# A change to a kernel

A Trainium2 kernel in raw Bass. Each change is traced through the code before it is run; then its result is given, and at the end why.

## The inputs

From the reference program:

~~~python
D_MODEL = 1024
BATCH = 1
SEQ = 256
DEPTH = 2
HEAD_DIM = 64
ROPE_DIM = HEAD_DIM // 4
ROPE_THETA = 500000.0
NORM_EPS = 1e-6
NEG_INF = -1e30
FORCE_SCORE = 1e6
MOBA_HEADS = D_MODEL // (2 * HEAD_DIM)
MOBA_BLOCK = 256
MOBA_TOPK = 3
MOBA_QCHUNK = 32
DIFF_HEADS = D_MODEL // (4 * HEAD_DIM)
DIFF_VDIM = 2 * HEAD_DIM
DIFF_QCHUNK = 128
MOBA_W = MOBA_HEADS * HEAD_DIM
DIFF_QK_W = DIFF_HEADS * 2 * HEAD_DIM
DIFF_V_W = DIFF_HEADS * DIFF_VDIM
EVEN_IN = 3 * MOBA_W + 2 * DIFF_QK_W + DIFF_V_W
EVEN_MIX = MOBA_W + DIFF_V_W
NSA_HEADS = D_MODEL // HEAD_DIM
NSA_GROUP = 4
NSA_KV_HEADS = NSA_HEADS // NSA_GROUP
CMP_BLOCK = 32
CMP_STRIDE = 16
CMP_HIDDEN = 256
SLC_BLOCK = 64
SLC_TOPN = 16
WINDOW = 512
NSA_QCHUNK = 16
NSA_Q_W = NSA_HEADS * HEAD_DIM
NSA_KV_W = NSA_KV_HEADS * HEAD_DIM
ODD_IN = NSA_Q_W + 6 * NSA_KV_W + 3 * NSA_HEADS
ODD_MIX = NSA_Q_W
MOE_GROUPS = 4
MOE_PER_GROUP = 4
MOE_EXPERTS = MOE_GROUPS * MOE_PER_GROUP
MOE_TOPK = 2
MOE_FF = 256
DEPTH_2 = 1
def setup_inputs(seed=0):
    out = dict(first_inputs(seed))
    for name, value in second_inputs(seed + 1).items():
        if name != "x":
            out[name + "_2"] = value
    return out
def setup_inputs(seed=0):
    import zlib
    import numpy as np
    out = dict(_drawn_inputs(seed))
    spreads = {}
    factors = {'norm1_g': 8.0,
     'norm2_g': 3.541,
     'ev_lambda': 8.0,
     'ev_subln_g': 6.379,
     'od_cmp_pos': 5.244,
     'od_cmp_b1': 8.0,
     'od_cmp_b2': 27.39,
     'moe_bg': 6.619,
     'moe_be': 8.0,
     'b_mod_2': 3.979,
     'conv_b_2': 5.006,
     'd_skip_2': 5.72,
     'ssd_norm_w_2': 6.205,
     'forget_b_2': 25.776,
     'b_router_group_2': 18.442,
     'b_router_expert_2': 56.318,
     'ln2_b_2': 2.822}
    for name, (base, spread) in spreads.items():
        noise = np.random.default_rng([zlib.crc32(name.encode()), seed]).standard_normal(out[name].shape)
        drawn = base * np.exp(spread * noise) if base else spread * noise
        out[name] = jnp.asarray(drawn.astype(out[name].dtype))
    for name, factor in factors.items():
        out[name] = (out[name] * factor).astype(out[name].dtype)
    return out
~~~

## The kernel

This version passes the check below. Parts that the changes do not touch are left out, as marked.

~~~python
import math
from contextlib import ExitStack
import numpy as np
import concourse.bass as bass
from concourse import mybir
F32 = mybir.dt.float32
ALU = mybir.AluOpType
ACT = mybir.ActivationFunctionType
AX = mybir.AxisListType
P = 128
T = 256
TT = T // P
D = 1024
C = D // P
HD = 64
# ... lines 16 to 21 left out
LAMBDA_INIT = 0.8 - 0.6 * math.exp(0.0)
NSLOT = 6
SLOT = 4096
# ... lines 25 to 34 stand in the diff
    TILE[_name] = _n
    _n += _k
NTILES = _n
# ... lines 38 to 40 left out
for _moe in ("moe0", "moe1"):
# ... lines 42 to 46 left out
for _n in range(TILE["cmp"], TILE["cmp"] + 2):
    LOADS_PER_TILE[_n] = 1
LANDED = {}
_count = [0] * NSLOT
# ... lines 51 to 58 stand in the diff
TRANS_STAGES = [("h0", 4), ("qk0", 8), ("att0", 12), ("ob", 2), ("h1", 4),
                ("h2", 4), ("qkv1", 12), ("cmph", 1), ("att1", 48), ("h3", 4),
                ("h4", 4), ("xs", 4), ("btok", 1), ("gated", 4), ("qk2", 4), ("att2", 8),
# ... lines 62 to 67 left out
PROJ_STAGES = [("evin", 6, 1, 1), ("evout", 2, 0, 1), ("odin", 6, 1, 1), ("odout", 2, 0, 1),
               ("xbc", 4, 1, 1), ("z", 2, 1, 0), ("ssdo", 2, 1, 1),
               ("atto", 2, 1, 1), ("wo", 2, 0, 1)]
# ... lines 71 to 77 left out
SOFT = {"att0": 0, "att1": 8, "att2": 24}
OTB = {"att0": 0, "att1": 8, "att2": 16}
# ... lines 80 to 108 left out
def emit(nc, ctx, p, rope_dram, out):
# ... lines 110 to 113 left out
    hT = sb("hT", [P, C, T])
# ... lines 115 to 123 left out
    Pm = sb("Pm", [P, 2, 384])
# ... lines 125 to 127 left out
    ident = sb("ident", [P, P])
# ... lines 129 to 142 left out
    modc = sb("modc", [P, 18, C])
# ... lines 144 to 180 left out
    B = [ctx.enter_context(nc.psum_tensor(f"bank{i}", [P, 512], F32)) for i in range(8)]
    s = Semaphores(nc, ctx)
    for i in range(NSLOT):
        s[f"landed{i}"]
    landed = [s[f"landed{i}"] for i in range(NSLOT)]
    tile_used = s["tile_used"]
# ... lines 187 to 197 left out
    def proj_evacuated(eng, m):
        if PROJ_ACT[m]:
            eng.wait_ge(s["proj_act"], PROJ_ACT[m])
        if PROJ_DVE[m]:
# ... lines 202 to 209 stand in the diff
        g, steps = MOD_WORK[name]
        for n in steps:
            if t < n:
# ... lines 213 to 217 left out
    def mod_group_step(name, t, lag):
        if MOD_WORK[name] is None:
            return None
        g, steps = MOD_WORK[name]
# ... lines 222 to 230 left out
    def attention_items(stage_name):
        items = []
        u, k, o = SOFT[stage_name], TRANS[stage_name], OTB[stage_name]
        def pair_pv(vbuf, voff, ot, start, stop):
            def pv(pts):
                dst = [B[ot % 2][i * HD:(i + 1) * HD, 0:T] for i in range(2)]
                first = [(dst[i], vbuf[:, 0, voff[i]:voff[i] + HD], pts[i][:, 0:T], start, False) for i in range(2)]
# ... lines 238 to 339 left out
    def evacuate_p(eng, it, k, copy, done):
# ... lines 341 to 343 left out
        rows, width = (NCMP, T) if it["kind"] == "cmp" else (P, 384)
        copy(PT[0:rows, k % 2, 0:width], B[4 + k % 2][0:rows, 0:width]).then_inc(s[done], 1)
# ... lines 346 to 355 left out
    def _(sp):
        def slot_free(n):
            if isinstance(n, int):
                if n >= NSLOT:
                    sp.wait_ge(tile_used, n - NSLOT + 1)
            else:
                sp.wait_ge(tile_used, n - (NSLOT - 1))
        def load(n, slot, view, src, wait=True):
            if wait:
                slot_free(n)
            sp.dma_start(view, src).then_inc(landed[slot], 16)
        def kview(slot, width=512):
            return ring[slot][:].rearrange("p (c n) -> p c n", n=width)
        def columns(w, n0, col0, tiles):
            for j in range(tiles):
# ... lines 371 to 383 stand in the diff
            uv = wu.rearrange("e (c p) f -> e p c f", p=P)
            dv = wd.rearrange("(u e) (k p) d -> u p (e k) d", p=P, e=2)
            def pick(v, i):
                return v[i] if isinstance(i, int) else v[bass.ds(i, 1)].rearrange("o p c f -> (o p) c f")
            def inputs(u, n, slots):
                for j in range(2):
                    slot = slots[j]
                    slot_free(n + j)
                    kv = ring[slot][:].rearrange("p (g c f) -> p g c f", g=2, f=256)
                    sp.dma_start(kv[:, 0], pick(gv, 2 * u + j)).then_inc(landed[slot], 16)
                    sp.dma_start(kv[:, 1], pick(uv, 2 * u + j)).then_inc(landed[slot], 16)
            def down(u, n, slot):
                slot_free(n)
                sp.dma_start(kview(slot, D), pick(dv, u)).then_inc(landed[slot], 16)
            stream(n0, U, inputs, down)
        def moe_slices(wg, wu, wd):
            n = TILE["moe2"]
            for half in range(2):
                for w in (wg, wu):
                    wv = w.rearrange("e (c p) f -> c p e f", p=P)
                    for c in range(C):
                        load(n, n % NSLOT, kview(n % NSLOT, T), wv[c][:, :, T * half:T * (half + 1)])
                        n += 1
            wv = wd.rearrange("e (k p) m -> k p e m", p=P)
            for q in range(4):
                for k in range(4):
                    load(n, n % NSLOT, kview(n % NSLOT, T), wv[k][:, :, T * q:T * (q + 1)])
                    n += 1
        def stream(n0, U, inputs, down):
# ... lines 413 to 421 left out
            n = unit_tile(n0, u)
            inputs(u, n, [n % NSLOT, (n + 1) % NSLOT])
            down(u - 1, n + 2, (n + 2) % NSLOT)
            down(u, n + 3, (n + 3) % NSLOT)
        def moe_rest(name, wg, wu, wd):
            i, n_end = MOE[name]["idx"], TILE[name] + (48 if name == "moe2" else 24)
            F = wg.shape[-1]
# ... lines 429 to 432 left out
            over = overflows(sp, name)
            with sp.If(over > 0):
                sp.wait_ge(tile_used, n_end)
                with sp.Fori(0, 16) as e:
                    sp.wait_ge(s[f"rest_used{i}"], e + 1)
                    for slot, v, n in ((0, gv, C), (1, uv, C), (2, dv, nk)):
                        dst = ring[slot][:, 0:n * v.shape[-1]].rearrange("p (c f) -> p c f", c=n)
                        sp.dma_start(dst, v[bass.ds(e, 1)].rearrange("o p c f -> (o p) c f")).then_inc(
                            s[f"rest_landed{i}"], 16)
                sp.wait_ge(s[f"rest_used{i}"], 17)
        for tile, row, n, view in colrows:
            sp.dma_start(stage[row:row + n, tile, 0:P], view).then_inc(s["rows_loaded"], 16)
        columns(p["ada_w"][0], TILE["mod_a"], 0, 2)
        sp.dma_start(x[:], p["x"].rearrange("b (a q) d -> q (b a) d", q=P)).then_inc(s["x_loaded"], 16)
# ... lines 447 to 472 stand in the diff
        sp.wait_ge(s["result"], 1)
        sp.dma_start(out.rearrange("b (a p) d -> p (b a) d", p=P), x[:]).then_inc(s["stored"], 16)
        sp.wait_ge(s["stored"], 16)
    @block.gpsimd
    def _(pool):
        steps = [0]
        def step(ins):
            steps[0] += 1
            ins.then_inc(s["pool_step"], 1)
            pool.wait_ge(s["pool_step"], steps[0])
        g = nc.gpsimd
        step(g.memset(ident[:], 0.0))
        step(g.affine_select(out=ident[:], in_=ident[:], compare_op=ALU.not_equal, fill=1.0, base=0,
# ... lines 486 to 510 left out
        step(g.affine_select(out=cmp_live[:, 0:1], in_=cmp_live[:, 0:1], compare_op=ALU.is_ge, fill=0.0,
                             base=-31, pattern=[[0, 1]], channel_multiplier=1))
# ... lines 513 to 526 left out
        def power(dst, src):
            powers[0] += 1
            pool.wait_ge(s["var_ready"], powers[0])
            g.tensor_tensor(dst, src, nhalf[:, 0:src.shape[-1]], ALU.pow).then_inc(s["pow_done"], 1)
# ... lines 531 to 547 left out
    def _(act):
        a = nc.scalar
        def early(dst, src):
            act.dma_start(dst, src).then_inc(s["early_loads"], 16)
# ... lines 552 to 555 left out
        def small(dst, src):
            ndma[0] += 1
            act.dma_start(dst, src).then_inc(s["small_loads"], 16)
        def small_group(j):
# ... lines 560 to 569 left out
            elif j == 3:
                small(w48[:], p["od_w_in"][0].rearrange("(c q) n -> q c n", q=P)[:, :, 2560:2608])
                wv = p["w_in_2"][0].rearrange("(c q) n -> q c n", q=P)
                small(wdf[:, :, 0:16], wv[:, :, 3072:3088])
                small(wdf[:, :, 16:24], wv[:, :, 4624:4632])
# ... lines 575 to 587 left out
        def trans_out(name, op):
            for k in range(TRANS[name], TRANS_END[name]):
                if k % 2 == 0:
                    act.wait_ge(s["tr_ready"], k + 1)
# ... lines 592 to 598 stand in the diff
            if g >= 2 and g % 2:
                act.wait_ge(s["moe_added"], g // 2)
            elif g >= 2:
                act.wait_ge(s["proj_dve"], PROJ_DVE[PROJ["evout" if g == 2 else "odout"] + 1])
            a.copy(gate[:, 0:512], B[6][:])
            a.copy(gate[:, 512:1024], B[7][:]).then_inc(s["gate_rows"], 1)
# ... lines 605 to 611 stand in the diff
                    ins = a.activation(hT[:, c, :], bank[:, i * T:(i + 1) * T], ACT.Identity,
                                       bias=modc[:, shift, c:c + 1], scale=modc[:, scale, c:c + 1])
                return ins
            return op
        def chunks_to(dst, c0=0):
            def op(j, bank):
                return a.copy(dst[:, c0 + 2 * j:c0 + 2 * j + 2, :], bank[:])
# ... lines 619 to 623 left out
        def to_pb(j, b0, b1):
            return a.copy(pb[:, 0, 512 * j:512 * (j + 1)], b0[:])
        def attention(name):
            items = ITEMS[name]
            for t in range(len(items) + 3):
                if 0 <= t - 2 < len(items):
                    for k in items[t - 2]["tr"]:
                        if k % 2 == 0:
                            evacuate_p(act, items[t - 2], k, a.copy, "tr_act")
                G = mod_group_step(name, t, 0)
                if G is not None:
                    mod_out(G)
                if t < len(items) and items[t]["soft"] is not None:
# ... lines 637 to 639 left out
                    for q in range(2):
                        sl = slice(0, P) if q == 0 else slice(P, 384)
                        for i in range(2):
                            ins = a.activation(score[b][:, i, sl], score[b][:, i, sl], ACT.Exp, scale=-1.0,
                                               bias=nmx[:, b, q, i:i + 1], accum_out=rs[:, b, q, i:i + 1])
                    ins.then_inc(s["exp_done"], 1)
                if 0 <= t - 3 < len(items):
                    it = items[t - 3]
                    if it["evac"] is not None:
                        act.wait_ge(s["pv_done"], it["pvn"] + 1)
                        a.copy(it["evac"][0], it["evac"][1]).then_inc(s["ot_out"], 1)
                if name == "att2" and t < 4:
                    for tt in range(TT):
                        if tt:
                            tile_ready(act, TILE["gates"] + t)
                        else:
                            act.wait_ge(s["branch_ready"], t + 1)
                        dst = (pb[:, tt, 1024 + 512 * t:1536 + 512 * t] if t < 2
                               else satt[:, tt, 512 * (t - 2):512 * (t - 1)])
                        a.activation(dst, B[2 + tt][:], ACT.Sigmoid).then_inc(s["branch_out"], 1)
        def moe_act(name):
            d = MOE[name]
            n0, U, base, w = TILE[name], d["U"], d["unit"], d["width"]
            def silu(u, par):
                n = n0 if isinstance(u, int) and u == 0 else 3 * u + (n0 - 1)
                act.wait_ge(tile_used, n + 2)
                a.activation(silub[par][:, 0:256], B[4][:, 0:256], ACT.Silu).then_inc(s["silu_done"], 1)
            def outputs(u, par):
                for h in range(2):
                    if h == 0:
                        act.wait_ge(s["ye_ready"], u + (base + 1))
                    else:
                        act.wait_ge(tile_used, 3 * u + (n0 + (3 if isinstance(u, int) and u == U - 1 else 5)))
                    a.copy(ye[par][0:w, 512 * h:512 * (h + 1)], B[7][0:w, :]).then_inc(s["ye_out"], 1)
            def weights(u, par):
                act.wait_ge(s["swT_ready"], u + (base + 1))
                a.copy(swT[par][0:w, :], B[6][0:w, 0:T]).then_inc(s["swT_out"], 1)
# ... lines 677 to 692 left out
        def moe_rest_act(name):
# ... lines 694 to 696 left out
            with act.If(over > 0):
                for j in range(8):
                    act.wait_ge(s[f"rest_made{i}"], j + 1)
                    a.copy(combT[:, 2 * j:2 * j + 2, :], B[j % 4][:]).then_inc(s[f"rest_act{i}"], 1)
# ... lines 701 to 705 left out
        def wide_act():
            n0 = TILE["moe2"]
# ... lines 708 to 738 left out
            for b in range(5):
                act.wait_ge(s["wT_ready"], b + 1)
                a.copy(wT_pair[b], B[5 + b % 2][:]).then_inc(s["wT_out"], 1)
# ... lines 742 to 750 left out
            for q in range(4):
                if q >= 2:
                    act.wait_ge(s["wide_summed"], q - 1)
                for b in (0, 2, 4):
                    if b < 4:
                        act.wait_ge(s["wide_down"], 4 * q + b + 1)
                    else:
                        tile_ready(act, n0 + 32 + 4 * q + 3)
                    dst = out_wide[q % 2][:, 512 * b:512 * (b + 1)] if b < 4 else out_more[q % 2]
                    a.copy(dst, B[b][:]).then_inc(s["wide_out_act"], 1)
            moe_rest_act("moe2")
        mod_out(0)
        trans_out("h0", modulated(0, 0))
        for j in range(6):
            proj_out("evin", j, to_pb)
            small_group(j)
        trans_out("qk0", lambda j, bank: a.copy(A[:, 2 * j:2 * j + 2, :], bank[:]))
        act.wait_ge(s["lam_sums"], 1)
        a.activation(lam[:, 2:4], lam[:, 0:2], ACT.Exp).then_inc(s["lam_exp"], 1)
        attention("att0")
        gate_rows(0)
        trans_out("ob", lambda j, bank: a.activation(OT[:, 4 + 2 * j:6 + 2 * j, :], bank[:], ACT.Copy, scale=subc[:, 0:1]))
        gate_rows(1)
# ... lines 774 to 779 stand in the diff
        def odd_out(j, b0, b1):
            if j < 2:
                return a.copy(pb[:, 0, 512 * j:512 * (j + 1)], b0[:])
            return odd_kv(a.copy, j, 0, b0)
        for j in range(5):
            proj_out("odin", j, odd_out)
        act.wait_ge(s["tail_ready"], 1)
        m = PROJ["odin"] + 5
        a.activation(gts[:, 0, :], B[2 * (m % 2)][:, 0:48], ACT.Sigmoid)
        a.activation(gts[:, 1, :], B[2 * (m % 2) + 1][:, 0:48], ACT.Sigmoid).then_inc(s["proj_act"], 1)
        trans_out("qkv1", lambda j, bank: a.copy(A[:, 2 * j:2 * j + 2, :], bank[:]))
# ... lines 791 to 793 left out
        trans_out("cmph", lambda j, bank: a.copy(hidT_c, bank[:, 0:240]))
        act.wait_ge(s["kcmp_ready"], 1)
        a.activation(kcmpT[:], B[6][:, 0:60], ACT.Identity, bias=b2k[:, 0:1]).then_inc(s["kcmp_out"], 1)
        act.wait_ge(s["cscore_shifted"], 1)
        a.activation(pc, pc, ACT.Exp).then_inc(s["cscore_exp"], 1)
        attention("att1")
        gate_rows(2)
        gate_rows(3)
        act.wait_ge(s["proj_dve"], PROJ_DVE[PROJ["odout"] + 1])
        act.dma_start(rowp[:, 0, :], p["final_g"].partition_broadcast(P)).then_inc(s["rows_param"], 16)
# ... lines 804 to 809 stand in the diff
        act.wait_ge(s["dt_exp"], 1)
        a.activation(dts[:, 2], dts[:, 1], ACT.Ln, bias=1.0).then_inc(s["dt_ln"], 1)
        a.activation(cs[:, 3, 0:16], alog[:], ACT.Exp).then_inc(s["alog_exp"], 1)
        act.wait_ge(s["xT_padded"], 1)
        for j in range(4):
            proj_out("xbc", j, lambda j, b0, b1: a.copy(
# ... lines 816 to 819 left out
        a.copy(cs[:, 0, :], B[7][:, 0:32]).then_inc(s["cs_out"], 1)
# ... lines 821 to 829 left out
        trans_out("xs", lambda j, bank: a.copy(pb[:, j // 2, 512 * (j % 2):512 * (j % 2) + 512], bank[:]))
        trans_out("btok", lambda j, bank: a.copy(Btok, bank[:]))
        for g in range(4):
            act.wait_ge(s["state_ready"], g + 1)
            a.copy(stT[:, 256 * g:256 * (g + 1)], B[2 + g % 2][:, 0:256]).then_inc(s["state_out"], 1)
        act.wait_ge(s["xh_used"], 1)
        for q in range(8):
            act.wait_ge(s["seg_shifted"], q + 1)
            a.activation(mt[q % 2], mt[q % 2], ACT.Exp).then_inc(s["decay_done"], 1)
            if q < 6 and q % 2 == 0:
                act.wait_ge(s["qkv_ready"], q // 2 + 1)
                c0 = QKV_COL[q // 2]
                a.copy(pb[:, 0, c0:c0 + 512], B[4][:]).then_inc(s["qkv_act"], 1)
        def gated_out(j, bank):
            for i in range(2):
                c = 2 * j + i
# ... lines 846 to 851 stand in the diff
        act.dma_start(rowp[:, 1, :], p["ln1_b_2"][0].partition_broadcast(P)).then_inc(s["rows_param"], 16)
        for j in range(2):
            proj_out("ssdo", j, lambda j, b0, b1: a.copy(pb[:, 0, 2048 + 512 * j:2560 + 512 * j], b0[:]))
        trans_out("qk2", lambda j, bank: a.copy(A[:, 2 * j:2 * j + 2, :], bank[:]))
        attention("att2")
# ... lines 857 to 862 stand in the diff
        act.wait_ge(s["ln_scaled"], 1)
        routing_exp(act, "moe2")
        wide_act()
    @block.vector
    def _(dve):
        v = nc.vector
        steps = [0]
        def step(ins):
            steps[0] += 1
            ins.then_inc(s["dve_step"], 1)
            dve.wait_ge(s["dve_step"], steps[0])
# ... lines 874 to 878 left out
        def modulated(layer, kind):
            shift, scale = 6 * layer + kind, 6 * layer + kind + 1
            def op(j, bank):
                for i in range(2):
                    c = 2 * j + i
                    ins = v.tensor_scalar(hT[:, c, :], bank[:, i * T:(i + 1) * T], modc[:, scale, c:c + 1],
# ... lines 885 to 911 left out
        def normalise(dst, src, eps, center):
            scale_factor(src, eps, center)
            for tt in range(TT):
                if center:
                    ins = v.tensor_scalar(dst[:, tt, :], src[:, tt, :], mv[:, tt, 0:1], rstd[:, tt:tt + 1],
                                          ALU.subtract, ALU.mult)
                else:
                    ins = v.tensor_scalar(dst[:, tt, :], src[:, tt, :], rstd[:, tt:tt + 1], None, ALU.mult)
            return ins
        def mod_columns(G):
            layer, third = G // 3, G % 3
# ... lines 923 to 929 stand in the diff
                    gain = col("norm1_g" if third == 0 else "norm2_g", 8 * layer, C)
                    step(v.scalar_tensor_tensor(modc[:, kind, :], modc[:, kind, :], 1.0, gain, ALU.add, ALU.mult))
            else:
                part = {0: slice(2 * G + 1, 2 * G + 2), 1: slice(2 * G, 2 * G + 1), 2: slice(2 * G, 2 * G + 2)}[third]
                step(v.tensor_scalar(modc[:, part, :], modc[:, part, :], 1.0, None, ALU.add))
            v.memset(mark[:, 1:2], 0.0).then_inc(s["mod_ready"], 1)
        def attention(name):
            items = ITEMS[name]
            for t in range(len(items) + 3):
# ... lines 939 to 981 left out
                G = mod_group_step(name, t, 2)
                if G is not None:
                    mod_columns(G)
        def residual(name, gate, alpha=None):
            layer = ("evout", "odout", "wo").index(name)
            dve.wait_ge(s["gate_rows"], 2 * layer + 1)
# ... lines 988 to 1060 left out
        def experts(name, gate):
            d = MOE[name]
            i, n0, U, base, w, n = d["idx"], TILE[name], d["U"], d["unit"], d["width"], d["slots"]
# ... lines 1064 to 1111 left out
            dve.wait_ge(s["gate_rows"], 2 * i + 2)
# ... lines 1113 to 1212 left out
        def wide_experts(gate):
            n0 = TILE["moe2"]
# ... lines 1215 to 1254 left out
            dve.wait_ge(s["gate_rows"], 6)
# ... lines 1256 to 1298 left out
        for j in range(6):
            proj_out("evin", j, to_pb)
# ... lines 1301 to 1304 left out
        attention("att0")
# ... lines 1306 to 1319 left out
        residual("evout", gate1)
        normalise(pb[:, :, 0:D], x[:], RMS_EPS, False).then_inc(s["xn_ready"], 1)
        trans_out("h1", modulated(0, 3))
# ... lines 1323 to 1328 stand in the diff
                return v.tensor_copy(pb[:, 1, 512 * j:512 * (j + 1)], b1[:])
            return odd_kv(v.tensor_copy, j, 1, b1)
        for j in range(5):
            proj_out("odin", j, odd_out)
# ... lines 1333 to 1348 left out
        for kv in range(2):
            tile_ready(dve, TILE["cmp"] + kv)
# ... lines 1351 to 1374 left out
        attention("att1")
        residual("odout", gate1)
        normalise(pb[:, :, 0:D], x[:], RMS_EPS, False).then_inc(s["xn_ready"], 1)
        trans_out("h3", modulated(1, 3))
        routing("moe1")
        experts("moe1", gate2)
# ... lines 1381 to 1386 stand in the diff
            ins = v.tensor_tensor(dts[:, 0, tt, :], B[6][:, 32 * tt:32 * tt + 24], bdf[:], ALU.add)
        step(ins)
# ... lines 1389 to 1400 left out
        for j in range(4):
            proj_out("xbc", j, lambda j, b0, b1: v.tensor_copy(
                xT[:, 4 * j + 2:4 * j + 4, 3:259], b1[:].rearrange("p (c t) -> p c t", t=T)))
        proj_evacuated(dve, PROJ["xbc"] + 3)
# ... lines 1405 to 1430 left out
        for q in range(9):
# ... lines 1432 to 1458 left out
            if q < 6 and q % 2 == 1:
                tile_ready(dve, TILE["qkv"] + q // 2)
# ... lines 1461 to 1463 left out
        dve.wait_ge(s["proj_act"], PROJ_ACT[PROJ["z"] + 1])
        for tt, silu_z in enumerate((gate1, gate2)):
# ... lines 1466 to 1471 stand in the diff
                ins = v.tensor_scalar(OT[:, c, :], bank[:, i * T:(i + 1) * T], col("ssd_norm_w_2", c), None,
                                      ALU.mult)
            return ins
        trans_out("gated", gated_out)
        for j in range(2):
            proj_out("ssdo", j, lambda j, b0, b1: v.tensor_copy(pb[:, 1, 2048 + 512 * j:2560 + 512 * j], b1[:]))
        trans_out("qk2", lambda j, bank: v.tensor_copy(A[:, 2 * j:2 * j + 2, :], bank[:]))
        attention("att2")
        for j in range(2):
            proj_out("atto", j, to_pb, n=TILE["atto"])
        proj_evacuated(dve, PROJ["atto"] + 1)
        dve.wait_ge(s["branch_out"], 8)
        mg = pb[:, :, D:2 * D]
# ... lines 1485 to 1490 stand in the diff
        v.memset(mark[:, 1:2], 0.0).then_inc(s["ln_scaled"], 1)
        normalise(pb[:, :, 0:D], x[:], LN_EPS, True).then_inc(s["xn_ready"], 1)
        trans_out("h5", modulated(2, 3))
        routing("moe2")
# ... lines 1495 to 1499 left out
    def _(pe):
        mm = nc.tensor.matmul
        def transposes(name, sources):
            for k in range(TRANS[name], TRANS_END[name]):
                if k >= 2:
                    trans_evacuated(pe, k - 2)
                for dst, src in sources(k - TRANS[name], B[4 + k % 2]):
                    n = src.shape[0]
                    ins = nc.tensor.transpose(dst, src, ident[0:n, 0:n])
# ... lines 1509 to 1514 left out
        def landed_tile(n):
            pe.wait_ge(landed[n % NSLOT], LANDED[n])
            return ring[n % NSLOT][:].rearrange("p (c n) -> p c n", n=512)
# ... lines 1518 to 1520 left out
        def project(name, tiles, lhs):
            for j in range(tiles):
# ... lines 1523 to 1530 left out
                ins.then_inc(tile_used, 1)
        def mod_tile(G, k, chunks=range(C)):
            if k == 0 and chunks[0] == 0 and G:
                pe.wait_ge(s["mod_raw_out"], G)
            w = landed_tile(MOD_TILE[G] + k)
# ... lines 1536 to 1542 stand in the diff
                ins.then_inc(tile_used, 1)
        def mod_turn(G):
            pe.wait_ge(s["mod_raw_out"], G + 1)
# ... lines 1546 to 1553 stand in the diff
                pe.wait_ge(s["gate_rows"], g)
            for b in range(C):
                ins = mm(B[6 + b // 4][:, (b % 4) * P:(b % 4 + 1) * P],
                         modc[:, 6 * (g // 2) + (5 if g % 2 else 2), b:b + 1].broadcast_to([P, P]), ident[:],
                         start=True, stop=True)
            ins.then_inc(s["gate_spread"], 1)
        def attention(name):
            items = ITEMS[name]
            for t in range(len(items) + 2):
# ... lines 1563 to 1590 left out
                G = mod_group_step(name, t, 1)
# ... lines 1592 to 1595 left out
                if name == "att2" and t < 4:
                    w = landed_tile(TILE["gates"] + t)
                    for tt in range(TT):
# ... lines 1599 to 1603 left out
                        ins.then_inc(tile_used if tt else s["branch_ready"], 1)
                if 0 <= t - 1 < len(items):
                    it = items[t - 1]
                    for i, k in enumerate(it["tr"]):
                        bank = B[4 + k % 2]
                        trans_evacuated(pe, k - 2)
                        if it["kind"] == "cmp":
                            pe.wait_ge(s["pc_ready"], 1)
                            for tt in range(TT):
                                n0 = (16 * tt + it["h"] + i) * NCMP
# ... lines 1614 to 1639 left out
        def experts(name, hname):
            d = MOE[name]
            i, n0, U = d["idx"], TILE[name], d["U"]
# ... lines 1643 to 1645 left out
            def landed_at(n_static, turn):
                slot = n_static % NSLOT
                if isinstance(turn, int):
                    pe.wait_ge(landed[slot], LANDED[n_static + 6 * turn])
                else:
                    per = LANDED[n_static + 6] - LANDED[n_static]
                    pe.wait_ge(landed[slot], turn * per + LANDED[n_static])
                return ring[slot][:]
            def inputs(n_tile, turn, u, par, first_unit=False):
# ... lines 1655 to 1658 left out
                wv = [landed_at(n_tile + b, turn).rearrange("p (g c f) -> p g c f", g=2, f=256) for b in range(2)]
                for c in range(C):
                    for b in range(2):
                        ins = mm(B[4][n * b:n * (b + 1), :], h3[:, c, n * b:n * (b + 1)], wv[b][:, :, c, :],
                                 start=c == 0, stop=c == C - 1)
                        if c == C - 1:
                            ins.then_inc(tile_used, 1)
# ... lines 1666 to 1685 left out
            def down(n_tile, turn, u, par, h):
# ... lines 1687 to 1697 left out
                ins.then_inc(tile_used if h else s["ye_ready"], 1)
# ... lines 1699 to 1752 left out
        def moe_rest_pe(name):
            i, large = MOE[name]["idx"], name == "moe2"
            over = overflows(pe, name)
            with pe.If(over > 0):
# ... lines 1757 to 1770 left out
                F = 512 if large else 256
                with pe.Fori(0, 16) as e:
                    pe.wait_ge(s[f"rest_landed{i}"], 48 * e + 48)
                    for slot in range(2):
                        wv = ring[slot][:, 0:C * F].rearrange("p (c f) -> p c f", f=F)
# ... lines 1776 to 1792 left out
        def wide_experts():
            n0 = TILE["moe2"]
# ... lines 1795 to 1811 left out
            def slice_of(n):
                pe.wait_ge(landed[n % NSLOT], LANDED[n])
                return ring[n % NSLOT][:].rearrange("p (e f) -> p e f", f=T)
            def inputs(p, c, ids):
# ... lines 1816 to 1837 left out
                ins.then_inc(tile_used, 1)
# ... lines 1839 to 1868 left out
            def down(q, k, ids):
# ... lines 1870 to 1897 left out
                ins.then_inc(tile_used, 1)
# ... lines 1899 to 1945 left out
            moe_rest_pe("moe2")
        pe.wait_ge(s["constants"], 1)
        pe.wait_ge(s["rows_loaded"], 16 * len(colrows))
        for t in range(3):
            rows = (P, P, 57)[t]
# ... lines 1951 to 1959 stand in the diff
        stage_transposed(pe, "h0")
        project("evin", 6, hT)
# ... lines 1962 to 1964 left out
        proj_evacuated(pe, PROJ["evin"] + 5)
        attention("att0")
        gate_spread(0)
        pe.wait_ge(s["ob_ready"], 1)
# ... lines 1969 to 1981 stand in the diff
        stage_transposed(pe, "h2")
        project("odin", 5, hT)
        m = PROJ["odin"] + 5
        bank_pair_free(m)
        for tt in range(TT):
            for c in range(C):
                ins = mm(B[2 * (m % 2) + tt][:, 0:48], hT[:, c, tt * P:(tt + 1) * P], w48[:, c, :],
# ... lines 1989 to 1991 left out
        proj_evacuated(pe, PROJ["odin"] + 5)
        transposes("qkv1", from_tokens(pb))
        for kv in range(2):
            n = TILE["cmp"] + kv
            pe.wait_ge(landed[n % NSLOT], LANDED[n])
            pe.wait_ge(s["blocks_ready"], kv + 1)
            w = ring[n % NSLOT][:].rearrange("p (c f) -> p c f", f=256)
# ... lines 1999 to 2001 left out
            ins.then_inc(tile_used, 1)
# ... lines 2003 to 2018 left out
        for tt in range(TT):
            for h in range(16):
                rows = slice((h % 2) * HD, (h % 2 + 1) * HD)
                slot = 8 * tt + h // 2
                ins = mm(B[6 + h % 2][:, slot * NCMP:(slot + 1) * NCMP],
                         A[rows, h // 2, tt * P:(tt + 1) * P], kcmpT[rows, (h // 4) * NCMP:(h // 4 + 1) * NCMP],
                         start=True, stop=True)
        ins.then_inc(s["cscore_ready"], 1)
        pe.wait_ge(s["cscore_out"], 1)
# ... lines 2028 to 2040 stand in the diff
        stage_transposed(pe, "h4")
        for tt in range(TT):
            for c in range(C):
                ins = mm(B[6][:, 32 * tt:32 * tt + 24], hT[:, c, tt * P:(tt + 1) * P], wdf[:, c, :],
                         start=c == 0, stop=c == C - 1)
        ins.then_inc(s["dt_ready"], 1)
        for j in range(4):
            m = PROJ["xbc"] + j
            w = landed_tile(TILE["xbc"] + j)
            if j >= 2:
                bank_pair_free(m)
            for a in range(4):
                for c in range(C):
                    ins = mm(B[2 * (m % 2) + a // 2][:, (a % 2) * T:(a % 2 + 1) * T], w[:, c, a * P:(a + 1) * P],
                             hT[:, c, :], start=c == 0, stop=c == C - 1)
            ins.then_inc(tile_used, 1)
# ... lines 2057 to 2063 left out
        project("z", 2, hT)
# ... lines 2065 to 2079 left out
        for q in range(9):
# ... lines 2081 to 2091 left out
            if q < 6:
                if q >= 2:
                    pe.wait_ge(s["qkv_act"] if q % 2 == 0 else s["qkv_dve"], q // 2)
                w = landed_tile(TILE["qkv"] + q // 2)
                for c in range(C):
                    ins = mm(B[4 + q % 2][:], hT[:, c, (q % 2) * P:(q % 2 + 1) * P], w[:, c, :],
                             start=c == 0, stop=c == C - 1)
                ins.then_inc(tile_used if q % 2 else s["qkv_ready"], 1)
            if q >= 1:
# ... lines 2101 to 2108 left out
                pe.wait_ge(s["m_ready"], r0 + 1)
                for r in range(4):
                    h = 4 * g + r
# ... lines 2112 to 2117 stand in the diff
        stage_transposed(pe, "gated")
        project("ssdo", 2, OT)
        pe.wait_ge(s["qkv_act"], 3)
# ... lines 2121 to 2123 left out
        for j in range(2):
            proj_evacuated(pe, PROJ["ssdo"] + j)
        attention("att2")
# ... lines 2127 to 2129 left out
        n = TILE["atto"]
        pe.wait_ge(landed[n % NSLOT], LANDED[n])
        w = ring[n % NSLOT][:].rearrange("p (c n) -> p c n", n=D)
        for j in range(2):
            m = PROJ["atto"] + j
            for tt in range(TT):
                for c in range(4):
# ... lines 2137 to 2142 stand in the diff
        project("wo", 2, OT)
        gate_spread(5)
        pe.wait_ge(s["gate_rows"], 6)
# ... lines 2146 to 2148 left out
_NAMES = ("x c norm1_g norm2_g final_g ada_w ada_b ev_w_in ev_w_out ev_lambda ev_subln_g od_w_in od_w_out "
          "od_cmp_pos od_cmp_w1 od_cmp_b1 od_cmp_w2 od_cmp_b2 moe_wg moe_bg moe_we moe_be moe_w_gate moe_w_up "
          "moe_w_down c_2 w_mod_2 b_mod_2 w_in_2 conv_w_2 conv_b_2 dt_bias_2 a_log_2 d_skip_2 ssd_norm_w_2 "
# ... lines 2152 to 2175 left out
~~~

## The check

Each version is built for the chip and then run in the instruction-level simulator with its race detector on. The run must end, and the outputs must be finite and agree with the reference within bounds. A version can fail by a data race, a semaphore race, a deadlock, NaN or inf, wrong values, a read of memory that it has not written, or a refusal by the build. The simulator fills memory that was never written with NaN and refuses most reads of bytes that still belong to an earlier tile. The race detector takes semaphore waits and drains, with what follows from them, as order. Queue order serves between TensorE's matmuls and transposes, except in the row-tile case below; on another engine it does not order a compute instruction's write after an earlier compute instruction's read, whatever the distance. It also counts as data races, when nothing orders them, two engines on one PSUM bank and 32-partition quadrant, reads included; two matmuls from different row tiles of one tiling mode into one bank and quadrant; and two Pool instructions in which different Q7 cores both read or both write the same 16 partitions, the cores being counted from each operand's start partition. A wait on an engine's compute instruction covers its earlier compute instructions. Most reads of SBUF or PSUM bytes last written under another tensor's name are refused, padding included.

## Change 1, to the kernel above

~~~diff
--- before.py
+++ after.py
@@ -25,10 +25,10 @@
 NEARLY, NSMALL = 3, 25
 NCMP = (T - 32) // 16 + 1
 GELU = ACT.Gelu_apprx_tanh
-PHASES = [("mod_a", 4), ("evin", 6), ("mod_b", 12), ("evout", 2), ("moe0", 24),
-          ("odin", 5), ("cmp", 2), ("mod_c", 20), ("odout", 2), ("moe1", 24),
-          ("xbc", 4), ("z", 2), ("qkv", 3), ("ssdo", 2), ("gates", 4), ("atto", 1),
-          ("wo", 2), ("moe2", 48)]
+PHASES = [("mod_a", 4), ("evin", 6), ("mod_b", 8), ("evout", 2), ("moe0", 24), ("mod_h2", 4),
+          ("odin", 5), ("cmp", 2), ("mod_c", 8), ("odout", 2), ("moe1", 24), ("mod_h4", 4),
+          ("xbc", 4), ("z", 2), ("qkv", 3), ("mod_gated", 4), ("ssdo", 2), ("gates", 4), ("atto", 1),
+          ("mod_merged", 4), ("wo", 2), ("moe2", 48)]
 TILE = {}
 _n = 0
 for _name, _k in PHASES:
@@ -51,8 +51,10 @@
 for _n in range(NTILES):
     _count[_n % NSLOT] += 16 * LOADS_PER_TILE[_n]
     LANDED[_n] = _count[_n % NSLOT]
-MOD_TILE = ([TILE["mod_a"]] + [TILE["mod_b"] + 4 * _g for _g in range(3)]
-            + [TILE["mod_c"] + 4 * _g for _g in range(5)])
+MOD_TILE = [TILE["mod_a"], TILE["mod_b"], TILE["mod_b"] + 4, TILE["mod_h2"], TILE["mod_c"], TILE["mod_c"] + 4,
+            TILE["mod_h4"], TILE["mod_gated"], TILE["mod_merged"]]
+MOD_RAW_BANK = [2, 2, 2, 7, 2, 2, 7, 7, 7]
+MOD_TURN_BANK = [3, 3, 3, 6, 3, 3, 6, 6, 6]
 TRANS = {}
 def unit_tile(base, u):
     return base + (3 * u - 1 if u else 0)
@@ -202,8 +204,11 @@
             eng.wait_ge(s["proj_dve"], PROJ_DVE[m])
     def tile_ready(eng, n):
         eng.wait_ge(tile_used, n + 1)
-    mod_raw = [hT[:, 2 * b:2 * b + 2, :].rearrange("p a t -> p (a t)") for b in range(2)]
-    MOD_WORK = {"att0": (1, (3, 3, 2)), "att1": (4, (5, 5, 5, 5, 4)), "att2": None}
+    def mod_raw(G):
+        if MOD_RAW_BANK[G] == 7:
+            return Pm[:].rearrange("p a b -> p (a b)")[:, 0:512]
+        return hT[:, 2 * (G % 2):2 * (G % 2) + 2, :].rearrange("p a t -> p (a t)")
+    MOD_WORK = {"att0": (1, (4, 4)), "att1": (4, (12, 12)), "att2": None}
     def mod_chunk_steps(name, t):
         if MOD_WORK[name] is None:
             return []
@@ -371,13 +376,6 @@
                 n = n0 + j
                 load(n, n % NSLOT, kview(n % NSLOT),
                      w.rearrange("(c p) n -> p c n", p=P)[:, :, col0 + 512 * j:col0 + 512 * (j + 1)])
-        def ada(n0, w):
-            wv = w.rearrange("(c p) n -> p c n", p=P)
-            with sp.Fori(0, 2) as i:
-                for j in range(6):
-                    slot = (n0 + j) % NSLOT
-                    sp.wait_ge(tile_used, 6 * i + (n0 + j - NSLOT + 1))
-                    sp.dma_start(kview(slot), wv[:, :, bass.ds(3072 * i + 512 * j, 512)]).then_inc(landed[slot], 16)
         def moe_small(name, wg, wu, wd):
             n0, U = TILE[name], 8
             gv = wg.rearrange("e (c p) f -> e p c f", p=P)
@@ -447,26 +445,28 @@
         columns(p["ada_w"][0], TILE["mod_a"] + 2, 1024, 2)
         columns(p["ev_w_in"][0], TILE["evin"], 0, 6)
         columns(p["ada_w"][0], TILE["mod_b"], 2048, 8)
-        columns(p["ada_w"][1], TILE["mod_b"] + 8, 0, 4)
         columns(p["ev_w_out"][0], TILE["evout"], 0, 2)
         moe_small("moe0", p["moe_w_gate"][0], p["moe_w_up"][0], p["moe_w_down"][0])
         moe_rest("moe0", p["moe_w_gate"][0], p["moe_w_up"][0], p["moe_w_down"][0])
+        columns(p["ada_w"][1], TILE["mod_h2"], 0, 4)
         columns(p["od_w_in"][0], TILE["odin"], 0, 5)
         for j in range(2):
             n = TILE["cmp"] + j
             load(n, n % NSLOT, kview(n % NSLOT, 256), p["od_cmp_w1"][0, j].rearrange("(r p) f -> p r f", p=P))
         columns(p["ada_w"][1], TILE["mod_c"], 2048, 8)
-        ada(TILE["mod_c"] + 8, p["w_mod_2"][0])
         columns(p["od_w_out"][0], TILE["odout"], 0, 2)
         moe_small("moe1", p["moe_w_gate"][1], p["moe_w_up"][1], p["moe_w_down"][1])
         moe_rest("moe1", p["moe_w_gate"][1], p["moe_w_up"][1], p["moe_w_down"][1])
+        columns(p["w_mod_2"][0], TILE["mod_h4"], 0, 4)
         columns(p["w_in_2"][0], TILE["xbc"], 1024, 4)
         columns(p["w_in_2"][0], TILE["z"], 0, 2)
         columns(p["w_in_2"][0], TILE["qkv"], 3088, 3)
+        columns(p["w_mod_2"][0], TILE["mod_gated"], 2048, 4)
         columns(p["w_ssd_o_2"][0], TILE["ssdo"], 0, 2)
         columns(p["w_in_2"][0], TILE["gates"], 4632, 4)
         n = TILE["atto"]
         load(n, n % NSLOT, kview(n % NSLOT, D), p["w_att_o_2"][0].rearrange("(c p) n -> p c n", p=P))
+        columns(p["w_mod_2"][0], TILE["mod_merged"], 4096, 4)
         columns(p["w_o_2"][0], TILE["wo"], 0, 2)
         moe_slices(p["w_gate_2"][0], p["w_up_2"][0], p["w_down_2"][0])
         moe_rest("moe2", p["w_gate_2"][0], p["w_up_2"][0], p["w_down_2"][0])
@@ -592,7 +592,7 @@
                     op(k - TRANS[name], B[4]).then_inc(s["tr_act"], 1)
         def mod_out(G):
             tile_ready(act, MOD_TILE[G] + 3)
-            a.copy(mod_raw[G % 2], B[2][:]).then_inc(s["mod_raw_out"], 1)
+            a.copy(mod_raw(G), B[MOD_RAW_BANK[G]][:]).then_inc(s["mod_raw_out"], 1)
         def gate_rows(g):
             act.wait_ge(s["gate_spread"], g + 1)
             gate = gate2 if g % 2 else gate1
@@ -605,7 +605,7 @@
         def modulated(layer, kind):
             shift, scale = 6 * layer + kind, 6 * layer + kind + 1
             def op(j, bank):
-                if j == 0:
+                if j < 2:
                     act.wait_ge(s["mod_ready"], 3 * layer + (3 if kind else 1))
                 for i in range(2):
                     c = 2 * j + i
@@ -774,6 +774,7 @@
         trans_out("h1", modulated(0, 3))
         routing_exp(act, "moe0")
         moe_act("moe0")
+        mod_out(3)
         act.wait_ge(s["moe_added"], 1)
         act.dma_start(b1c, p["od_cmp_b1"][0].partition_broadcast(60)).then_inc(s["b1_loaded"], 16)
         trans_out("h2", modulated(1, 0))
@@ -804,6 +805,7 @@
         trans_out("h3", modulated(1, 3))
         routing_exp(act, "moe1")
         moe_act("moe1")
+        mod_out(6)
         trans_out("h4", modulated(2, 0))
         act.wait_ge(s["dt_abs"], 1)
         a.activation(dts[:, 1], dts[:, 1], ACT.Exp).then_inc(s["dt_exp"], 1)
@@ -846,6 +848,7 @@
                 ins = a.activation(OT[:, c, :], bank[:, i * T:(i + 1) * T], ACT.Copy,
                                    scale=col("ssd_norm_w_2", c))
             return ins
+        mod_out(7)
         trans_out("gated", gated_out)
         act.wait_ge(s["final_scaled"], 1)
         act.dma_start(rowp[:, 0, :], p["ln1_g_2"][0].partition_broadcast(P)).then_inc(s["rows_param"], 16)
@@ -857,6 +860,7 @@
         gate_rows(4)
         for j in range(2):
             proj_out("atto", j, to_pb, n=TILE["atto"])
+        mod_out(8)
         trans_out("merged", lambda j, bank: a.copy(OT[:, 2 * j:2 * j + 2, :], bank[:]))
         gate_rows(5)
         trans_out("h5", modulated(2, 3))
@@ -923,7 +927,7 @@
             dst = modc[:, 2 * G:2 * G + 2, :].rearrange("p a b -> p (a b)")
             dve.wait_ge(s["mod_turned"], G + 1)
             bias = col("ada_b", 48 * layer + 16 * third, 16) if layer < 2 else col("b_mod_2", 16 * third, 16)
-            step(v.tensor_tensor(dst, B[3][:].rearrange("p (b r) -> p b r", r=32)[:, :, 0], bias, ALU.add))
+            step(v.tensor_tensor(dst, B[MOD_TURN_BANK[G]][:].rearrange("p (b r) -> p b r", r=32)[:, :, 0], bias, ALU.add))
             if layer < 2:
                 if third != 1:
                     kind = 2 * G + (1 if third == 0 else 0)
@@ -1323,6 +1327,7 @@
         routing("moe0")
         experts("moe0", gate2)
         normalise(pb[:, :, 0:D], x[:], RMS_EPS, False).then_inc(s["xn_ready"], 1)
+        mod_columns(3)
         trans_out("h2", modulated(1, 0))
         def odd_out(j, b0, b1):
             if j < 2:
@@ -1381,6 +1386,7 @@
         normalise_gain(1, RMS_EPS, False)
         v.memset(mark[:, 1:2], 0.0).then_inc(s["final_scaled"], 1)
         normalise(pb[:, :, 0:D], x[:], LN_EPS, True).then_inc(s["xn_ready"], 1)
+        mod_columns(6)
         trans_out("h4", modulated(2, 0))
         dve.wait_ge(s["dt_ready"], 1)
         for tt in range(TT):
@@ -1466,6 +1472,7 @@
             ins = v.tensor_tensor(yv[:, tt], yv[:, tt], silu_z[:], ALU.mult)
         step(ins)
         normalise(yv, yv, LN_EPS, False).then_inc(s["gated_ready"], 1)
+        mod_columns(7)
         def gated_out(j, bank):
             for i in range(2):
                 c = 2 * j + i
@@ -1485,6 +1492,7 @@
         v.tensor_tensor(mg, mg, pb[:, :, 2 * D:3 * D], ALU.mult)
         step(v.tensor_tensor(satt, satt, pb[:, :, 0:D], ALU.mult))
         v.tensor_tensor(mg, mg, satt, ALU.add).then_inc(s["merged_ready"], 1)
+        mod_columns(8)
         trans_out("merged", lambda j, bank: v.tensor_copy(OT[:, 2 * j:2 * j + 2, :], bank[:]))
         residual("wo", gate1, ALPHA)
         normalise_gain(3, LN_EPS, True)
@@ -1536,7 +1544,7 @@
             c0 = C if G >= 6 else 0
             for c in chunks:
                 for q in range(4):
-                    ins = mm(B[2][32 * q:32 * (q + 1), k * P:(k + 1) * P],
+                    ins = mm(B[MOD_RAW_BANK[G]][32 * q:32 * (q + 1), k * P:(k + 1) * P],
                              cact[:, c0 + c:c0 + c + 1].broadcast_to([P, 32]), w[:, c, q * P:(q + 1) * P],
                              start=c == 0, stop=c == C - 1)
             if chunks[-1] == C - 1:
@@ -1546,8 +1554,13 @@
             if G:
                 pe.wait_ge(s["mod_ready"], G)
             for k in range(4):
-                ins = nc.tensor.transpose(B[3][:, k * P:(k + 1) * P], mod_raw[G % 2][:, k * P:(k + 1) * P], ident[:])
+                ins = nc.tensor.transpose(B[MOD_TURN_BANK[G]][:, k * P:(k + 1) * P],
+                                          mod_raw(G)[:, k * P:(k + 1) * P], ident[:])
             ins.then_inc(s["mod_turned"], 1)
+        def mod_group(G):
+            for k in range(4):
+                mod_tile(G, k)
+            mod_turn(G)
         def gate_spread(g):
             pe.wait_ge(s["mod_ready"], 3 * (g // 2) + (3 if g % 2 else 2))
             if g % 2:
@@ -1951,9 +1964,7 @@
             nc.tensor.transpose(B[4 + t][:, 0:rows], stage[0:rows, t, 0:P],
                                 ident[0:rows, 0:rows]).then_inc(s["cols_transposed"], 1)
         pe.wait_ge(s["cact_ready"], 1)
-        for k in range(4):
-            mod_tile(0, k)
-        mod_turn(0)
+        mod_group(0)
         pe.wait_ge(s["xn_ready"], 1)
         xn = pb[:, :, 0:D]
         transposes("h0", from_tokens(xn))
@@ -1969,13 +1980,14 @@
         transposes("ob", from_tokens(pb))
         stage_transposed(pe, "ob")
         pe.wait_ge(s["ot_out"], 8)
-        pe.wait_ge(s["mod_ready"], 4)
+        pe.wait_ge(s["mod_ready"], 3)
         project("evout", 2, OT)
         gate_spread(1)
         pe.wait_ge(s["gate_rows"], 2)
         pe.wait_ge(s["xn_ready"], 2)
         transposes("h1", from_tokens(xn))
         experts("moe0", "h1")
+        mod_group(3)
         pe.wait_ge(s["moe_added"], 1)
         pe.wait_ge(s["xn_ready"], 3)
         transposes("h2", from_tokens(xn))
@@ -2028,13 +2040,14 @@
         attention("att1")
         gate_spread(2)
         pe.wait_ge(s["ot_out"], 16)
-        pe.wait_ge(s["mod_ready"], 9)
+        pe.wait_ge(s["mod_ready"], 6)
         project("odout", 2, OT)
         gate_spread(3)
         pe.wait_ge(s["gate_rows"], 4)
         pe.wait_ge(s["xn_ready"], 4)
         transposes("h3", from_tokens(xn))
         experts("moe1", "h3")
+        mod_group(6)
         pe.wait_ge(s["moe_added"], 2)
         pe.wait_ge(s["xn_ready"], 5)
         transposes("h4", from_tokens(xn))
@@ -2112,6 +2125,7 @@
                     ins = mm(bank[:, r * HD:(r + 1) * HD], mt[r0 % 2][:, r * P:(r + 1) * P],
                              pb[:, tt, D + h * HD:D + (h + 1) * HD], start=True, stop=True)
                 ins.then_inc(s["y_ready"], 1)
+        mod_group(7)
         pe.wait_ge(s["y_out"], 8)
         pe.wait_ge(s["gated_ready"], 1)
         transposes("gated", from_tokens(pb, lambda c: 2 * D + P * c))
@@ -2137,6 +2151,8 @@
                     ins = mm(B[2 * (m % 2) + tt][:], OT[:, c, tt * P:(tt + 1) * P],
                              w[:, c, 512 * j:512 * (j + 1)], start=c == 0, stop=c == 3)
         ins.then_inc(tile_used, 1)
+        pe.wait_ge(s["gate_rows"], 5)
+        mod_group(8)
         pe.wait_ge(s["merged_ready"], 1)
         transposes("merged", from_tokens(pb, lambda c: D + P * c))
         stage_transposed(pe, "merged")
~~~

### Trace

1. The hunks, in order.
- `PHASES`: `mod_b` 12 to 8 tiles, `mod_c` 20 to 8; four new phases of 4 tiles (`mod_h2`, `mod_h4`, `mod_gated`, `mod_merged`).
- `MOD_TILE` is relisted. Groups 3, 6, 7, 8 use raw bank 7 and turn bank 6.
- `mod_raw(G)` is 512 columns of `Pm` for those groups, `hT` otherwise. `MOD_WORK` keeps groups 1, 2 in att0 and 4, 5 in att1.
- SP: `ada` is removed; four `columns` calls are placed at the new phases.
- ACT: `mod_out` takes the bank from the table; `j == 0` becomes `j < 2`; `mod_out(3)`, `(6)`, `(7)`, `(8)` are added.
- DVE: `mod_columns` reads `B[MOD_TURN_BANK[G]]`; four calls are added.
- PE: banks from the tables, new `mod_group`, `mod_ready` waits 4 to 3 and 9 to 6, four calls added, and `gate_rows` 5 before group 8.

2. Tile numbers. New `TILE`: mod_a 0, evin 4, mod_b 10, evout 18, moe0 20, mod_h2 44, odin 48, cmp 53, mod_c 55, odout 63, moe1 65, mod_h4 89, xbc 93, z 97, qkv 99, mod_gated 102, ssdo 106, gates 108, atto 112, mod_merged 113, wo 117, moe2 119, end 167. The old sum was also 167. PE order is `experts("moe0")`, group 3, odin, and so on through atto, group 8, wo. This equals the SP order, so `tile_used` counts in step. Columns: group 6 takes 0 to 2047, group 7 2048 to 4095, group 8 4096 to 6143, the same 6144 columns that `ada` streamed. Each `load` waits in `slot_free`, replacing the wait that went with `ada`.

3. Are the ring slots safe beside `moe_rest`? Tile 44 goes to slot 2 after `tile_used >= 39`. On the overflow branch SP first passes `sp.wait_ge(s[f"rest_used{i}"], 17)`, which closes reuse of slots 0 to 2. `landed_at` uses `per = LANDED[n_static + 6] - LANDED[n_static]`; some of its callers are left out, and the slot is computed from `n_static % NSLOT`, which follows the shift from 24 to 20.

4. Shapes. `Pm` is `[P, 2, 384]`, 768 columns flat, so `[:, 0:512]` is in range. `mod_out` writes all 512 columns under the name `Pm` before `mod_turn` reads them, ordered by `pe.wait_ge(s["mod_raw_out"], G + 1)`. ScalarE reads PSUM and writes SBUF; the transpose reads SBUF and writes PSUM. Both are legal.

5. `mod_ready` counts. After att0 the count is 3 (groups 0, 1, 2), after `mod_columns(3)` 4, after att1 6, then 7, 8, 9. `modulated(1, 0)` waits for 4, `(1, 3)` for 6, `(2, 0)` for 7, `(2, 3)` for 9; each producer precedes. `gate_spread(4)` waits for `3*2 + 2 = 8`. Its call is left out; `gate_rows(4)` stands after att2, later than group 7. `gate_spread(5)` waits for 9 and follows group 8. With `j < 2` ACT waits at its first transpose whichever parity `k` has. No cycle appears among these waits. The step schedule for `(4, 4)` and `(12, 12)` is computed in lines left out.

6. Group 8, bank 7. The last earlier reader is `a.copy(gate[:, 512:1024], B[7][:])` in `gate_rows(4)`, which raises `gate_rows` to 5. `pe.wait_ge(s["gate_rows"], 5)` covers it and the read of `B[6]` before it. `gate_spread(5)` then rewrites banks 6 and 7; its wait for `mod_ready` 9 follows the stepped read of `B[6]` in `mod_columns(8)`, which itself follows `mod_out(8)` through `mod_turned`. Closed.

7. Group 3, bank 7. `mod_group(3)` is placed straight after `experts("moe0", "h1")` and before `pe.wait_ge(s["moe_added"], 1)`. Who uses bank 7 in the experts? ACT does, in `outputs`:
`a.copy(ye[par][0:w, 512 * h:512 * (h + 1)], B[7][0:w, :]).then_inc(s["ye_out"], 1)`.
For the last unit, u = 7, h = 1, it waits for `tile_used >= 3*7 + 20 + 3 = 44`, the last increment of moe0, made by `down` on tile 43. It then reads `B[7]`, from partition 0 over all 512 columns.

8. What does PE wait for before writing bank 7? `mod_tile(3, 0)` has two waits: `mod_raw_out >= 3`, met during att0, and `landed_tile(44)`, a DMA that SP issues after `tile_used >= 39`. Its first matmul writes `B[7][0:32, 0:128]` with `start=True`, the quadrant that the copy reads. Neither wait names `ye_out`. Queue order places this matmul after the last `down` matmul, but not after ACT's copy, which starts only once that matmul completes. On the printed lines alone the two accesses are unordered, and the Trainium skill page "PSUM — Partial Sum Buffer" states that two engines on one bank and quadrant at once collide.

9. Can an earlier PE wait close it? `ye` is an SBUF buffer filled on ACT under `ye_out`, and `swT` is filled beside it. The lines of `experts` after `down` (1699 to 1752), the consumers of `ye` and the users of `ye_out` are all left out. A PE consumer of the last `ye` would wait for the final `ye_out` and would cover bank 7. That cannot be read here. In the passing order the next printed PE wait was `moe_added`, so any reader of bank 7 covered only by `moe_added` is now exposed. The same holds for group 6 after moe1.

10. Group 7. `mod_group(7)` is placed before `pe.wait_ge(s["y_out"], 8)`. The last loop trip writes `bank[:, r * HD:(r + 1) * HD]` and raises `y_ready`; the definition of `bank` is left out. In that loop banks 4 and 5 are taken by qkv (`B[4 + q % 2]`), and banks 2 and 3 held the state. If the y output or a segment product sits in bank 7, group 7's first matmul, which waits only for `mod_raw_out >= 7` and tile 102, overwrites it with no wait on `y_out`. Bank 6 is safer in part: `mod_turn(7)` follows `mod_out(7)` on ACT, but `mod_ready` 7 dates from before h4 and does not order it after a later DVE reader of bank 6. Earlier readers, `cs` from `B[7]` and `dts` from `B[6]`, lie many waits back.

11. `Pm` reuse. `mod_out(8)` writes `Pm` after att2. Its wait for `tile_used >= 117` follows PE's att2 work, covering PE's reads of `Pm`. Later attention writes to `Pm` come after `mod_columns(G)` on DVE, hence after `mod_turned`. Whether `Pm` serves as scratch in the MoE or SSD code is left out.

12. Weighing. Counts, slots, shapes and semaphore values agree, so deadlock, refusal and wrong columns are unlikely. Three of the four new groups write bank 7 one line ahead of the wait (`moe_added`, `y_out`) that marked the end of the preceding stage, and only group 8 received a wait for it. The first met is group 3 against the last `B[7]` copy of moe0, which no printed wait orders; groups 6 and 7 follow. An unprinted wait could close each, so this is probable and not certain. The forecast is a PSUM data race on bank 7.

Verdict before the run: it fails with a data race (chance of passing: 42 in 100).

### Result

The version passed the check. It also gave the right result on a Trainium2 chip.

## Why change 1 passed

A near version failed with a data race:

~~~text
RaceCondition: Single-core race (core 0)
READ(modc) without proper synchronization with prior op WRITE(modc) which is DVE instruction #810, but this READ is only synchronized with DVE instructions through #809.
Prior Instruction I-3089 : DVE TensorTensor wait:S[mod_turned]>=7 out=[dt.float32@modc_set+96:[[144, 128], [1, 16]]] in=[dt.float32@bank6_set:[[512, 128], [32, 16]], dt.float32@cols_set+128:[[384, 128], [1, 16]]] op=AluOpType.add  update:S[dve_step]++1
[cut]
~~~

From that version to this one:

~~~diff
--- before.py
+++ after.py
@@ -606,5 +606,5 @@
             shift, scale = 6 * layer + kind, 6 * layer + kind + 1
             def op(j, bank):
-                if j == 0:
+                if j < 2:
                     act.wait_ge(s["mod_ready"], 3 * layer + (3 if kind else 1))
                 for i in range(2):
~~~

The riskiest read is ScalarE's use of `modc` at stage h4. `mod_columns(6)` now runs after `normalise(...).then_inc(s["xn_ready"], 1)`, so TensorE's `xn_ready` wait, and `tr_ready` behind it, do not cover it. Of `mod_ready`, `mod_turn(6)` waits only for 6. The old `pe.wait_ge(s["mod_ready"], 9)` before `odout` protected this read; it is now 6.

ScalarE's `trans_out` acts only `if k % 2 == 0`. The stages before h4 sum to 4+8+12+2+4+4+12+1+48+4 = 99 (the summing lines are left out), so ScalarE gets j = 1 and 3, and `if j == 0` never fires. With `if j < 2`, j = 1 waits for `mod_ready` 7, raised at the end of `mod_columns(6)`.

The near version's message fits: `mod_turned>=7` is G = 6, `modc_set+96` is `modc[:, 12:14, :]` at 8 columns each, and the source is bank6. The reader is cut off, but on the printed lines only `modulated(2, 0)` reads those columns outside `mod_columns`, and the repair adds only a ScalarE wait, so it is the h4 `a.activation`; #809 is likely the `xn_ready` instruction.

The rule is that a read must be ordered after another engine's write, here by a semaphore wait. The Trainium skill page "Trainium Architecture — The Big Picture" states it; the message says only that this READ was not synchronized with the prior WRITE. Stage h2 starts at 30, so j = 0 fires there; h3 and h5 are covered by TensorE's waits for 6 and 9.

The trace in hindsight. Step 12 went wrong; step 8 holds as worded, and so does step 9 on bank 7, since they speak only of the printed lines and of cases left open. Step 9 named the closing case, "A PE consumer of the last `ye` would wait for the final `ye_out`", and could not read it. Step 12 still forecast a race because "no printed wait orders" the pair, taking a wait missing from a partly printed `experts` as probably absent. The printed code pointed the other way: `ye[par][0:w, ...]` and `swT[par][0:w, :]` share `w` partitions, likely as operands of a TensorE matmul that must be ordered after ACT's copies into `ye`. Both halves h also reuse `B[7]`, so TensorE likely waits on `ye_out` between them, though that wait alone does not reach the last copy.

The detector counts PSUM bank conflicts and reported none for groups 3, 6 or 7 on the path run; whether the `over > 0` branch ran is not shown.

Step 5 saw that `j < 2` holds "whichever parity `k` has" but never summed `TRANS_STAGES` to h4. The tile and semaphore counts recount correctly.

To carry over. When a producer moves later and a broad wait is lowered, check for each consuming engine that its own guarded wait really executes, running conditions such as `k % 2 == 0` and `j == 0` with the stage's real start index. A wait missing from a partly printed function is an open question and does not show a race.
